# A change to a kernel

A Trainium2 kernel in raw Bass. Each change is traced through the code before it is run; then its result is given, and at the end why.

## The inputs

From the reference program:

~~~python
D_MODEL = 2048
BATCH = 1
SEQ = 256
DEPTH = 1
CHUNK = 64
D_MIX = D_MODEL
N_GROUPS = 4
GROUP_W = D_MIX // N_GROUPS
HEAD_DIM = 64
A_HEADS = GROUP_W // HEAD_DIM
A_HEAD_DIM = HEAD_DIM
A_LORA_W = 64
A_LORA_A = 64
A_LORA_G = 128
A_GN_EPS = A_HEAD_DIM * 1e-5
B_HEADS = GROUP_W // HEAD_DIM
B_HEAD_DIM = HEAD_DIM
IDX_HEADS = 4
IDX_DIM = 64
TOPK_MAX = 256
Q_BLOCK = 128
C_HEADS = GROUP_W // HEAD_DIM
C_HEAD_DIM = HEAD_DIM
LEFT_CHUNKS = 8
REL_CLIP = 256
D_HEADS = GROUP_W // HEAD_DIM
D_KEY_DIM = HEAD_DIM // 2
D_VAL_DIM = HEAD_DIM
RET_GN_EPS = 1e-5
D_FF = 256 * ((8 * D_MODEL // 3 + 255) // 256)
CONV_W = 3
LN_EPS = 1e-5
DEEPNORM_ALPHA = (2 * DEPTH) ** 0.25
DEEPNORM_BETA = (8 * DEPTH) ** -0.25
A_SPLITS = (GROUP_W, GROUP_W, GROUP_W, A_LORA_W, A_LORA_A, A_LORA_G)
B_SPLITS = (GROUP_W, B_HEAD_DIM, B_HEAD_DIM, IDX_HEADS * IDX_DIM, IDX_DIM, IDX_HEADS)
C_SPLITS = (GROUP_W, GROUP_W, GROUP_W)
A_COLS = sum(A_SPLITS)
B_COLS = sum(B_SPLITS)
def setup_inputs(seed: int = 0) -> dict:
    key = jax.random.key(seed)
    ks = iter(jax.random.split(key, 32))
    nrm = lambda shape, scale: jax.random.normal(next(ks), shape, F32) * scale
    L = DEPTH
    return {
        'x': nrm((BATCH, SEQ, D_MODEL), 1.0),
        'c': nrm((BATCH, D_MODEL), 1.0),
        'w_mod': nrm((L, D_MODEL, 6 * D_MODEL), 0.2 * D_MODEL ** -0.5),
        'b_mod': nrm((L, 6 * D_MODEL), 0.01),
        'w_in': nrm((L, D_MODEL, N_IN), D_MODEL ** -0.5),
        'rwkv_mu': jax.random.uniform(next(ks), (L, A_COLS), F32),
        'rwkv_w0': jax.random.uniform(next(ks), (L, GROUP_W), F32, -6.0, 1.0),
        'rwkv_w2': nrm((L, A_LORA_W, GROUP_W), 0.1 * A_LORA_W ** -0.5),
        'rwkv_a0': nrm((L, GROUP_W), 0.1),
        'rwkv_a2': nrm((L, A_LORA_A, GROUP_W), 0.1 * A_LORA_A ** -0.5),
        'rwkv_g2': nrm((L, A_LORA_G, GROUP_W), A_LORA_G ** -0.5),
        'rwkv_kk': 0.85 + nrm((L, GROUP_W), 0.05),
        'rwkv_ka': 1.0 + nrm((L, GROUP_W), 0.05),
        'rwkv_rk': nrm((L, A_HEADS, A_HEAD_DIM), 0.1),
        'rwkv_ln_g': 1.0 + nrm((L, GROUP_W), 0.02),
        'rwkv_ln_b': nrm((L, GROUP_W), 0.02),
        'chunk_rel_bias': nrm((L, C_HEADS, 2 * REL_CLIP + 1), 0.1),
        'w_out': nrm((L, D_MIX, D_MODEL), DEEPNORM_BETA * D_MIX ** -0.5),
        'ln1_g': 1.0 + nrm((L, D_MODEL), 0.02),
        'ln1_b': nrm((L, D_MODEL), 0.02),
        'w_up': nrm((L, D_MODEL, 2 * D_FF), D_MODEL ** -0.5),
        'conv_w': nrm((L, CONV_W, D_FF), CONV_W ** -0.5),
        'conv_b': nrm((L, D_FF), 0.02),
        'w_down': nrm((L, D_FF, D_MODEL), DEEPNORM_BETA * D_FF ** -0.5),
        'ln2_g': 1.0 + nrm((L, D_MODEL), 0.02),
        'ln2_b': nrm((L, D_MODEL), 0.02),
    }
def setup_inputs(seed=0):
    import zlib
    import numpy as np
    out = dict(_drawn_inputs(seed))
    spreads = {}
    factors = {'b_mod': 3.5,
     'rwkv_w2': 8.0,
     'rwkv_a0': 8.0,
     'rwkv_a2': 8.0,
     'rwkv_kk': 8.0,
     'rwkv_ka': 7.767,
     'rwkv_ln_g': 25.128,
     'rwkv_ln_b': 26.469,
     'chunk_rel_bias': 41.836,
     'ln1_g': 2.714,
     'ln1_b': 2.771,
     'conv_b': 8.0,
     'ln2_g': 22.997,
     'ln2_b': 22.07}
    for name, (base, spread) in spreads.items():
        noise = np.random.default_rng([zlib.crc32(name.encode()), seed]).standard_normal(out[name].shape)
        drawn = base * np.exp(spread * noise) if base else spread * noise
        out[name] = jnp.asarray(drawn.astype(out[name].dtype))
    for name, factor in factors.items():
        out[name] = (out[name] * factor).astype(out[name].dtype)
    return out
~~~

## The kernel

This version passes the check below. Parts that the changes do not touch are left out, as marked.

~~~python
import concourse.bass as bass
from concourse import mybir
from contextlib import ExitStack
D, T, P = 2048, 256, 128
KT = D // P
CHUNK, HD = 64, 64
GW = 512
HEADS = GW // HD
D_FF = 256 * ((8 * D // 3 + 255) // 256)
FT = D_FF // P
A_COLS, B_COLS, C_COLS, D_COLS = 3 * GW + 256, GW + 2 * HD + 4 * 64 + 64 + 4, 3 * GW, 2 * 256 + 2 * GW
B0, C0, D0 = A_COLS, A_COLS + B_COLS, A_COLS + B_COLS + C_COLS
# ... lines 13 to 18 left out
RING = 4
AHEAD = 3
FIRST_RING = 8
N_IN_BLOCKS, N_OUT_BLOCKS, N_UP, N_DOWN_BLOCKS = 12, 4, D_FF // 512, 4
CH_IN = KT // 2
CH_DOWN = FT // 2
N0_OUT = N_IN_BLOCKS * CH_IN
N0_UP = N0_OUT + N_OUT_BLOCKS * CH_IN
N0_DOWN = N0_UP + 2 * N_UP * CH_IN
N_ALL = N0_DOWN + N_DOWN_BLOCKS * CH_DOWN
MOD_W = 1024
MOD_PARTS = 6 * D // MOD_W
# ... lines 31 to 33 left out
SH1, SC1, GT1, SH2, SC2, GT2 = (16 * i for i in range(6))
# ... lines 35 to 37 left out
LEVELS = 6
# ... lines 39 to 41 left out
PR = dict(mu=0, w0=14, a0=18, kk=22, ka=26, rk=30, conv_b=34, conv2=34 + FT,
          conv0=128, conv1=128 + FT, ln1_g=128 + 2 * FT, ln1_b=128 + 2 * FT + 16)
# ... lines 44 to 53 left out
K_BLOCK, R_BLOCK, V_BLOCK, QI_BLOCK, LORA = 0, 1, 2, 3, "lora"
# ... lines 55 to 59 left out
        return (b, 4 * g, 4) if b == LORA else (b, 4 * g + 2 * (i in (1, 4, 6)), 2)
    if n < 4 * CH_IN:
        return QI_BLOCK, 4 * (n - GROUPS * GROUP_CHUNKS), 4
    b, j = divmod(n, CH_IN)
    return b, 2 * j, 2
DONE_IN = {23: K_BLOCK, 24: LORA, 26: R_BLOCK, 28: V_BLOCK, 32: QI_BLOCK} | \
# ... lines 66 to 72 stand in the diff
RW_TO = RW_FROM + UNITS * len(RW) // 2
AT_FROM = RW_TO + 2
MIX = [("indexer", i) for i in range(4)] + [("attention", i) for i in range(2 * (HEADS + 2))] + \
      [("retention", i) for i in range(5)] + [("norm", i) for i in range(2)]
FINISH = ["sa0", "state", "rhs1", "y1"]
def rw_stage(n, half):
    k = 2 * (n - RW_FROM) + half
    return (k // len(RW), RW[k % len(RW)]) if 0 <= k < UNITS * len(RW) else (None, "")
def finish_step(n, half):
    u, stage = rw_stage(n, half)
    if u and stage in FINISH:
        return u - 1, FINISH.index(stage)
# ... lines 85 to 108 left out
def step(names, name, u):
    return u * len(names) + names.index(name) + 1
def encoder_layer(nc, x, c, w_mod, b_mod, w_in, rwkv_mu, rwkv_w0, rwkv_w2, rwkv_a0, rwkv_a2, rwkv_g2,
                  rwkv_kk, rwkv_ka, rwkv_rk, rwkv_ln_g, rwkv_ln_b, chunk_rel_bias, w_out, ln1_g, ln1_b,
# ... lines 113 to 117 left out
    def sb(name, shape, off_kb, dt=f32):
        return nc.alloc_sbuf_tensor_at(name, shape, dt, offset=base + int(off_kb * 1024))
# ... lines 120 to 122 left out
    HH = sb("HH", [P, 2, KT, T], 48, f32r)
    HHI, HLO = HH[:, 0, :, :], HH[:, 1, :, :]
    LN2G, LN2B = sb("LN2G", [P, D], 48), sb("LN2B", [P, D], 56)
    GB2, ZT2 = sb("GB2", [P, D], 64), sb("ZT2", [P, 512], 76)
# ... lines 127 to 149 left out
    RH, SA = sb("RH", [P, P], 183), sb("SA", [P, P], 183.5)
    AR, BH, KH = sb("AR", [P, 2, 2, P], 184), sb("BH", [P, T], 186), sb("KH", [P, T], 187)
    RN, SQ = sb("RN", [P, 4, T], 188), sb("SQ", [P, 4, T], 154.25)
    PB, PTB = sb("PB", [P, 2, 384], 147), sb("PTB", [P, 2, 384], 150)
    SC, RL, SEL = sb("SC", [P, 384], 153), sb("RL", [P, 2, T], 154.5), sb("SEL", [P, 384], 156.5, bf16)
    STD, BIA = sb("STD", [P, 2, 384], 157.25), sb("BIA", [P, HEADS, T], 160.25)
    X0, X1 = sb("X0", [P, 2, D], 176), sb("X1", [P, 2, D], 176)
    YG = [sb(f"Y{g}", [P, 2, GW], 176 + 4 * i) for i, g in enumerate("ABCD")]
    YA, YD = YG[0], YG[3]
    XT, HTMP = sb("XT", [P, KT, T], 120), sb("HTMP", [P, 4, T], 172)
    XR, GB1 = sb("XR", [P, 2, D], 104), sb("GB1", [P, D], 120)
    BROW, ZT1 = sb("BROW", [P, 2, MOD_W], 128), sb("ZT1", [P, 512], 136)
    LN1G = sb("LN1G", [P, D], 168)
    LN1B = [sb("LN1B0", [P, D // 2], 193), sb("LN1B1", [P, D // 2], 201)]
    ACC2 = [sb("ACC2A", [P, MOD_W], 120), sb("ACC2B", [P, MOD_W], 164)]
    MODR2 = sb("MODR2", [P, RING, MOD_W], 144)
    CFT = sb("CFT", [P, CF_W], 192)
    PCOL, BMC, MC = sb("PCOL", [P, 256], 198), sb("BMC", [P, 96], 199), sb("MC", [P, 96], 199.5)
    SM = sb("SM", [P, 224], 199.875)
# ... lines 169 to 175 left out
    def pc(name, i=0):
        return PCOL[:, PR[name] + i:PR[name] + i + 1]
    def bc(ap, shape):
        return ap.unsqueeze(len(shape) - 1).broadcast_to(shape)
    IDENT, ONES, HEADS2, FLIP = cf("ident"), cf("ones"), cf("heads2"), cf("flip")
# ... lines 181 to 184 left out
    NM, SUM, REC = SM[:, 56:72], SM[:, 72:104], SM[:, 104:120]
# ... lines 186 to 188 left out
    BST, MV = SM[:, 56:104], SM[:, 104:112]
    SCG, SHB, CONV = SM[:, 120:136], SM[:, 136:152], SM[:, 152:168]
    with ExitStack() as ctx:
        def sem(name):
            return ctx.enter_context(nc.semaphore(name))
        GG = ctx.enter_context(nc.psum_tensor("G", [P, 4, 512], f32))
        MM = ctx.enter_context(nc.psum_tensor("M", [P, 4, 512], f32))
        G, M = [GG[:, i, :] for i in range(4)], [MM[:, i, :] for i in range(4)]
        raw_in = [sem(f"raw_in{i}") for i in range(RING)]
        mod_in = [sem(f"mod_in{i}") for i in range(FIRST_RING)]
        hi_done, lo_done = sem("hi_done"), sem("lo_done")
        w_used = sem("w_used")
        evac = [sem("evac_even"), sem("evac_odd")]
        mod_done, mod_sum, mod_col = sem("mod_done"), sem("mod_sum"), sem("mod_col")
        brow_in = sem("brow_in")
        c_in, cf_in, x_in, prow_in = sem("c_in"), sem("cf_in"), sem("x_in"), sem("prow_in")
# ... lines 205 to 211 stand in the diff
        lora_pe, prep_dve, prep_act = sem("lora_pe"), sem("prep_dve"), sem("prep_act")
        lnab_in, vw_act, vw_pe = sem("lnab_in"), sem("vw_act"), sem("vw_pe")
        centred, squared, var_sum, std_done = sem("centred"), sem("squared"), sem("var_sum"), sem("std_done")
        a_gate, a_done = sem("a_gate"), sem("a_done")
        ix_pe, ix_act, ix_dve, sel_done = sem("ix_pe"), sem("ix_act"), sem("ix_dve"), sem("sel_done")
        at_s, at_max, at_exp, at_turn, at_pt, at_pv, at_y = (sem("at_" + n) for n in
                                                            ("s", "max", "exp", "turn", "pt", "pv", "y"))
        ret_s, ret_m, ret_pv, ret_y, d_done = (sem("ret_" + n) for n in ("s", "m", "pv", "y", "done"))
        y_pe, y_hi, y_lo = sem("y_pe"), sem("y_hi"), sem("y_lo")
        gb_dve, gb_pe, gb_act = sem("gb_dve"), sem("gb_pe"), sem("gb_act")
        ln_var, ln_std, zn_done, zn_pe = sem("ln_var"), sem("ln_std"), sem("zn_done"), sem("zn_pe")
        x1_done = sem("x1_done")
        conv_cp, g_pre, g_sig = sem("conv_cp"), sem("g_pre"), sem("g_sig")
        g_low, g_sum, g_conv, g_mul = sem("g_low"), sem("g_sum"), sem("g_conv"), sem("g_mul")
        u_low, u_sum, f_prod, acc2_in = sem("u_low"), sem("u_sum"), sem("f_prod"), sem("acc2_in")
        f_hi, f_lo = sem("f_hi"), sem("f_lo")
        out_ready, out_sent, row0_done = [sem("out_ready0"), sem("out_ready1")], sem("out_sent"), sem("row0_done")
        dve_own, zeroed, evac_lora, rw_flip = sem("dve_own"), sem("zeroed"), sem("evac_lora"), sem("rw_flip")
# ... lines 230 to 233 left out
        EV1 = [EV0[0] + 4, EV0[1] + 4]
# ... lines 235 to 237 left out
        RAW_SHIFT = raw_count(N0_OUT) - 16 * (N0_OUT // RING + 1)
# ... lines 239 to 244 left out
        def pair(b):
            if b == V_BLOCK:
                return M[0], M[1]
            return (M[2],) if b == LORA else (G[2 * (b % 2)], G[2 * (b % 2) + 1])
        def out_pair(b):
            return G[2 * (b % 2)], G[2 * (b % 2) + 1]
        def down_pair(b):
            return M[2 * (b % 2)], M[2 * (b % 2) + 1]
        def wide(w, s):
            return w[:, s, :, :].rearrange("p k n -> p (k n)").rearrange("p (k n) -> p k n", k=4)
        def dup_views(dst, s):
            d, r = dst[:, s, :, :], RAW[:, s, :, :]
            two = lambda lo: r[:, :, lo:lo + 64].unsqueeze(2).broadcast_to((P, 2, 2, 64))
            return [(d[:, :, 0:128].rearrange("p k (a n) -> p k a n", a=2), two(0)),
                    (d[:, :, 128:256].rearrange("p k (a n) -> p k a n", a=2), two(128)),
                    (d[:, :, 256:320], r[:, :, 64:128]), (d[:, :, 320:324], r[:, :, 192:196])]
        block = ctx.enter_context(nc.Block())
        @block.sync
        def _(sp):
# ... lines 264 to 270 left out
            for g, name, src, n in [
# ... lines 272 to 275 left out
                    (1, "conv1", cw(1), FT), (1, "ln1_g", r128(ln1_g), KT), (1, "ln1_b", r128(ln1_b), KT)]:
                r = PR[name] - 128 * g
                sp.dma_start(PROW[r:r + n, g, :], src).then_inc(prow_in, 16)
# ... lines 279 to 281 left out
            cols = {K_BLOCK: [(GW, GW)], LORA: [(3 * GW, 256)], R_BLOCK: [(0, GW)], V_BLOCK: [(2 * GW, GW)],
# ... lines 283 to 289 left out
            for n in range(N0_OUT):
# ... lines 291 to 299 left out
                if n == FIRST_CHUNKS + 5:
                    sp.wait_ge(h_lo, KT)
# ... lines 302 to 312 left out
            with sp.Fori(0, N_OUT_BLOCKS) as b:
                for j in range(CH_IN):
                    sp.wait_ge(lo_done, b * CH_IN + (N0_OUT + j - RING + 1))
                    sp.dma_start(RAW[:, j % RING, :, :], wo[:, 2 * j:2 * j + 2, ds(b * 512, 512)])\
                      .then_inc(raw_in[j % RING], 16)
            with sp.Fori(0, N_UP) as i:
                for j in range(2 * CH_IN):
                    half, jj = divmod(j, CH_IN)
                    sp.wait_ge(lo_done, i * (2 * CH_IN) + (N0_UP + j - RING + 1))
# ... lines 322 to 335 left out
            for n in range(4):
                t, cols = n // 2, slice(n % 2 * (D // 2), (n % 2 + 1) * (D // 2))
                sp.wait_ge(out_ready[t], n % 2 + 1)
                sp.dma_start(ov[:, t, cols], X1[:, t, cols]).then_inc(out_sent, 16)
            sp.wait_ge(out_sent, 64)
        @block.gpsimd
        def _(pool):
# ... lines 343 to 376 left out
            pool.wait_ge(zn_pe, 8)
            pool.wait_ge(zn_done, 4)
            pool.wait_ge(h_lo, 2 * KT)
# ... lines 380 to 389 left out
            pool.dma_start(LN1G[:, :], ln1_g[0, :].partition_broadcast(P)).then_inc(lnp_in, 16)
# ... lines 391 to 394 left out
        def _(act):
            def split_hi(n):
                if n < WHOLE or n >= N_ALL:
                    return
                s = n % RING
                act.wait_ge(raw_in[s], raw_count(n))
                if n >= RING:
                    act.wait_ge(w_used, n - RING + 1)
                if n // CH_IN == 5:
                    for dst, src in dup_views(WHI, s):
                        ins = act.activation(dst, src, ACT.Copy)
                    ins.then_inc(hi_done, 1)
                else:
                    act.activation(WHI[:, s, :, :], RAW[:, s, :, :], ACT.Copy).then_inc(hi_done, 1)
            def split_hi_at(s, groups, n):
                act.wait_ge(raw_in[s], groups * 16 + (RAW_SHIFT + 16))
                act.wait_ge(w_used, n + (1 - RING))
                act.activation(WHI[:, s, :, :], RAW[:, s, :, :], ACT.Copy).then_inc(hi_done, 1)
            act.wait_ge(c_in, 16)
            act.activation(CSG, CCOL, ACT.Sigmoid).then_inc(silu_c, 1)
            act.activation(SM[:, 220:221], CCOL[:, 0:1], ACT.Copy).then_inc(hi_done, WHOLE)
            for g, (dst, n) in enumerate([(PCOL[:, 0:122], 122), (PCOL[:, 128:248], 120), (BMC[:, :], 96)]):
                act.wait_ge(pcol_pe, g + 1)
                act.activation(dst, M[g][:, 0:n], ACT.Copy).then_inc(pcol_done, 1)
            for r in range(8):
                act.wait_ge(xt_pe, r + 1)
                act.activation(XT[:, 2 * r:2 * r + 2, :], G[r % 4][:, :], ACT.Copy).then_inc(xt_act, 1)
            for n in range(AHEAD):
                split_hi(n)
            for kt in range(KT):
# ... lines 425 to 427 left out
                act.wait_ge(h_new, kt + 1)
                act.activation(HHI[:, kt, :], XT[:, kt, :], ACT.Copy).then_inc(h_hi, 1)
            def evac_in(b):
                act.wait_ge(w_used, DONE_AT[b])
                banks = pair(b)
                if b in A_TILES:
                    for i in range(2 * len(banks)):
                        j = A_TILES[b] + i
                        act.activation(PA[:, j, :], banks[i // 2][:, (i % 2) * T:(i % 2) * T + T],
                                       ACT.Copy, scale=OMU[:, j:j + 1]).then_inc(mixed, 1)
                    return
                e = evac[b % 2]
                if b == QI_BLOCK:
                    act.activation(BQI[:, :, :], banks[0][:, :], ACT.Copy).then_inc(e, 1)
                elif b in (4, 6):
                    for i in range(2):
                        act.activation((BQ if b == 4 else CQ)[:, 2 * i:2 * i + 2, :], banks[i][:, :], ACT.Copy,
                                       scale=HD ** -0.5).then_inc(e, 1)
                elif b == 5:
                    act.activation(BK[:, :, :], banks[0][:, :], ACT.Copy).then_inc(e, 1)
                    act.activation(VWT[0:68, :], banks[1][0:68, 0:T], ACT.Copy).then_inc(vw_act, 1)
                elif b == 7:
                    for i in range(2):
                        act.activation(CK[:, 2 * i:2 * i + 2, :], banks[i][:, :], ACT.Copy).then_inc(e, 1)
                elif b in (8, 10):
                    for i in range(2):
                        act.activation((CV if b == 8 else DV)[:, i, :], banks[i][:, :], ACT.Copy).then_inc(e, 1)
# ... lines 455 to 457 left out
            def setup(what):
# ... lines 459 to 468 left out
                elif what == "squares":
                    act.wait_ge(evac[0], EV[K_BLOCK])
                    for u in range(UNITS):
                        act.activation(SQ[:, u, :], PA[:, 4 + u, :], ACT.Square, scale=pc("kk", u)).then_inc(kn_sq, 1)
# ... lines 473 to 486 left out
            def rwkv(u, stage):
                def pe():
                    act.wait_ge(rw_pe, step(RW, stage, u))
                if stage == "turn":
# ... lines 491 to 493 left out
                    act.activation(BON.rearrange("p (c h) -> p c h", c=2)[:, :, 2 * u:2 * u + 2],
                                   M[3][:, 256:260], ACT.Copy).then_inc(rw_act, 1)
# ... lines 496 to 499 left out
                elif stage == "rhs0":
                    pe()
                    act.activation(RH[:, :], M[2][:, 0:128], ACT.Copy).then_inc(rw_act, 1)
                elif stage == "sa0":
                    pe()
                    act.activation(SA[:, :], M[3][:, 0:128], ACT.Copy).then_inc(rw_act, 1)
                elif stage == "state":
                    pe()
                    act.activation(YA[:, 0, u * P:(u + 1) * P], M[0][:, 0:128], ACT.Copy).then_inc(rw_act, 1)
                elif stage == "rhs1":
                    pe()
                    act.activation(RH[:, 0:64], M[2][:, 0:64], ACT.Copy)
                    act.activation(RH[:, 64:128], M[3][:, 0:64], ACT.Copy).then_inc(rw_act, 1)
                    if u + 1 < UNITS:
                        decays(u + 1)
                elif stage == "sa1":
                    pe()
                    act.activation(SA[:, :], M[0][:, 0:128], ACT.Copy).then_inc(rw_act, 1)
                elif stage == "y1":
                    pe()
                    act.activation(YA[:, 1, u * P:u * P + 64], M[2][:, 0:64], ACT.Copy)
                    act.activation(YA[:, 1, u * P + 64:(u + 1) * P], M[3][:, 0:64], ACT.Copy).then_inc(rw_act, 1)
# ... lines 522 to 534 left out
            def attention(g, h):
                if h < HEADS:
# ... lines 537 to 540 left out
                    for t, (a, b) in enumerate([(0, 128), (128, 384)]):
                        k = g * 16 + t * 8 + h
                        ins = act.activation(PB[:, i % 2, a:b], M[i % 2][:, a:b], ACT.Exp,
                                             bias=NM[:, 2 * h + t:2 * h + t + 1], accum_out=SUM[:, k:k + 1])
                    ins.then_inc(at_exp, 1)
                if 1 <= h <= HEADS:
# ... lines 547 to 550 left out
                    act.activation(PTB[:, i % 2, :], M[2][:, 0:384], ACT.Copy).then_inc(at_pt, 1)
            def retention(a):
                if a == 4:
                    act.wait_ge(ret_pv, HEADS)
                    for t in range(2):
                        act.activation(YD[:, t, :], M[2 + t][:, :], ACT.Copy).then_inc(ret_y, 1)
# ... lines 557 to 560 left out
            for n in range(FIRST_CHUNKS, N0_OUT):
                for half in range(2):
                    u, f = due
                    if f in (0, 1):
                        head_norm(f, YA[:, :, u * P:(u + 1) * P], YSU[:, :, :], slice(4 * u, 4 * u + 4), u + 1)
                    if half == 1:
                        split_hi(n + AHEAD)
# ... lines 568 to 583 left out
                if n == DONE_AT[5]:
                    act.wait_ge(vw_pe, 1)
                    act.activation(BVW[:, :, :], G[3][:, 256:512].rearrange("p (t n) -> p t n", t=2)[:, :, 0:68],
                                   ACT.Copy).then_inc(evac[1], 1)
                if n == 10 * CH_IN - 1:
                    act.wait_ge(a_done, 1)
                if n + 1 < N0_OUT and n + 1 in DONE_IN:
                    evac_in(DONE_IN[n + 1])
            def y_tiles(rs):
                for r in rs:
                    act.wait_ge(y_pe, r + 1)
                    act.activation(HHI[:, 2 * r:2 * r + 2, :], M[r % 4][:, :], ACT.Copy).then_inc(y_hi, 1)
# ... lines 596 to 598 left out
            y_tiles((4, 5))
            for n in range(N0_OUT, N0_OUT + 4):
                split_hi(n + AHEAD)
            y_tiles((6, 7))
            for n in range(N0_OUT + 4, N0_OUT + 6):
                split_hi(n + AHEAD)
# ... lines 605 to 619 stand in the diff
                act.wait_ge(f_prod, i + 1)
                act.activation(FHI[:, ds(i * 4, 4), :], GF[:, :, :], ACT.Copy).then_inc(f_hi, 1)
            def up_block(i, early=0):
                for j in range(2 * CH_IN):
                    if j >= early:
                        split_hi_at((j + AHEAD) % RING, i * (2 * CH_IN // RING) + (N0_UP + j + AHEAD) // RING,
                                    i * (2 * CH_IN) + (N0_UP + j + AHEAD))
                    if j == 1 and not early:
                        f_high(i - 1)
                    if j == CH_IN - 1:
                        act.wait_ge(w_used, i * (2 * CH_IN) + (N0_UP + CH_IN))
                        if not early:
                            act.wait_ge(u_sum, i)
                        act.activation(SF[:, :, :], GG[:, :, T:2 * T], ACT.Copy).then_inc(g_low, 1)
                    if j == CH_IN:
# ... lines 635 to 638 left out
                        for k in range(4):
                            act.activation(GF[:, k, :], SUMS[:, k, :], ACT.Identity,
                                           scale=CONV[:, 4 + k:5 + k], bias=CONV[:, k:k + 1]).then_inc(g_pre, 1)
# ... lines 642 to 644 left out
                    if j == 2 * CH_IN - 1:
                        act.wait_ge(g_mul, i + 1)
                        act.wait_ge(w_used, i * (2 * CH_IN) + (N0_UP + 2 * CH_IN))
                        act.activation(SF[:, :, :], MM[:, :, T:2 * T], ACT.Copy).then_inc(u_low, 1)
            up_block(0, len(EARLY))
            with act.Fori(1, N_UP) as i:
                up_block(i)
            for n in range(N0_DOWN, N_ALL):
                split_hi(n + AHEAD)
# ... lines 654 to 656 left out
                if n == N0_DOWN + 2:
                    act.wait_ge(w_used, N0_DOWN)
                    for nb in range(4):
                        act.activation(GB2[:, nb * 512:(nb + 1) * 512], G[nb][:, :], ACT.Identity, bias=ONES[:, 0:1]).then_inc(gb_act, 1)
            for t in range(2):
                act.wait_ge(ln_var, 3 + t)
                act.activation(MV[:, 4 * t + 2:4 * t + 3], MV[:, 4 * t + 1:4 * t + 2], ACT.Sqrt,
                               bias=EPS[:, 0:1]).then_inc(ln_std, 1)
        @block.vector
        def _(dve):
            own = [0, None]
            def mark(ins):
                own[0] += 1
                return ins.then_inc(dve_own, 1)
            def settle():
                dve.wait_ge(dve_own, own[0] if own[1] is None else own[1] + own[0])
            def split_lo(n):
                if n < WHOLE or n >= N_ALL:
                    return
                s = n % RING
                dve.wait_ge(hi_done, n + 1)
                if n // CH_IN == 5:
                    for (dst, src), (h, _) in zip(dup_views(WLO, s), dup_views(WHI, s)):
                        ins = dve.tensor_tensor(dst, src, h.bitcast(f32), ALU.subtract)
                    ins.then_inc(lo_done, 1)
                else:
                    dve.tensor_tensor(WLO[:, s, :, :], RAW[:, s, :, :], WHI[:, s, :, :].bitcast(f32),
                                          ALU.subtract).then_inc(lo_done, 1)
            def split_lo_at(s, n):
                dve.wait_ge(hi_done, n + 1)
                dve.tensor_tensor(WLO[:, s, :, :], RAW[:, s, :, :], WHI[:, s, :, :].bitcast(f32),
                                  ALU.subtract).then_inc(lo_done, 1)
            def mod_add(m, t):
# ... lines 690 to 697 left out
                else:
                    dve.wait_ge(mod_done, q)
                    ins = dve.scalar_tensor_tensor(a, w, ck, a, ALU.mult, ALU.add)
                ins.then_inc(mod_done, 1)
            def mod_cols(m):
                dve.wait_ge(mod_sum, m + 1)
                if m < GROUPS:
                    two = lambda a: a[:, 0:32].rearrange("p (s k) -> p s k", s=2)[:, :, 4 * m:4 * m + 4]
                    dve.tensor_tensor(two(MC), M[3][:, 0:8].rearrange("p (s k) -> p s k", s=2), two(BMC), ALU.add)\
                       .then_inc(mod_col, 1)
                    return
                at = slice(8 * m + 16, 8 * m + 24)
                dve.tensor_tensor(MC[:, at], M[3][:, 0:8], BMC[:, at], ALU.add)\
                   .then_inc(mod_col, 1)
# ... lines 712 to 715 left out
            settle()
            for t in range(KT):
                mod_add(0, t)
            dve.wait_ge(pcol_done, 3)
            mark(dve.tensor_scalar(OMU, PCOL[:, 0:14], -1.0, 1.0, ALU.mult, ALU.add))
            mark(dve.tensor_scalar(BMC[:, SC1:SH2], BMC[:, SC1:SH2], 1.0, None, ALU.add))
            mark(dve.tensor_scalar(BMC[:, SC2:96], BMC[:, SC2:96], 1.0, None, ALU.add))
            settle()
            def h_split(kt, done):
                dve.wait_ge(h_hi, done + kt + 1)
                src = HTMP[:, kt % 4, :] if done else XT[:, kt, :]
                dve.tensor_tensor(HLO[:, kt, :], src, HHI[:, kt, :].bitcast(f32), ALU.subtract).then_inc(h_lo, 1)
            dve.wait_ge(xt_act, 8)
            def h_new_tile(kt):
                dve.tensor_scalar(XT[:, kt, :], XT[:, kt, :], MC[:, SC1 + kt:SC1 + kt + 1],
                                  MC[:, SH1 + kt:SH1 + kt + 1], ALU.mult, ALU.add).then_inc(h_new, 1)
            for g in range(GROUPS):
                mod_add(g + 1, 0)
                mod_cols(g)
                dve.wait_ge(mod_col, g + 1)
# ... lines 736 to 738 left out
                for kt in range(4 * g, 4 * g + 4):
                    h_split(kt, 0)
                if g == 0:
                    for n in range(AHEAD):
                        split_lo(n)
                if g < GROUPS - 1:
                    for t in range(MODS_BESIDE_H, KT):
                        mod_add(g + 1, t)
                        if t % 2:
                            split_lo(g * GROUP_CHUNKS + t // 2 - 1 + AHEAD)
            def evac_in(b):
                e, banks = evac_lora if b == LORA else evac[b % 2], pair(b)
                if b in A_TILES:
                    for i in range(2 * len(banks)):
                        j = A_TILES[b] + i
                        dve.wait_ge(mixed, MIXED[b] + 2 * (i // 2) + 2)
                        dve.scalar_tensor_tensor(PA[:, j, 1:T], banks[i // 2][:, (i % 2) * T:(i % 2) * T + T - 1],
                                                 pc("mu", j), PA[:, j, 1:T], ALU.mult, ALU.add).then_inc(e, 1)
# ... lines 757 to 765 left out
            def setup(what):
# ... lines 767 to 771 left out
                elif what.startswith("inverse"):
                    settle()
# ... lines 774 to 803 left out
            def rwkv(u, stage):
                def done(ins):
# ... lines 806 to 841 left out
                elif stage.startswith("dx"):
                    pe()
                    last = stage == f"dx{LEVELS}"
# ... lines 845 to 871 left out
            def head_norm(part, y, squares, s, count, eps):
# ... lines 873 to 876 left out
                if part == 0:
# ... lines 878 to 881 left out
                    dve.tensor_tensor(yv, yv, spread(s1), ALU.add).then_inc(centred, 1)
                elif part == 1:
# ... lines 884 to 886 left out
                    dve.tensor_scalar(s2, s2, 1.0 / HD, eps, ALU.mult, ALU.add).then_inc(var_sum, 1)
# ... lines 888 to 920 left out
            def indexer(i):
                if i == 0:
                    dve.wait_ge(evac[1], EV[5])
# ... lines 924 to 932 left out
                dve.scalar_tensor_tensor(sc, RL[:, i % 2, 0:w], W4[:, i:i + 1],
                                         sc if h else CBT[:, CB["band"] + a:CB["band"] + a + w],
                                         ALU.mult, ALU.add).then_inc(ix_dve, 1)
# ... lines 936 to 983 left out
            for n in range(FIRST_CHUNKS, N0_OUT):
                for half in range(2):
# ... lines 986 to 1009 left out
                    if half == 1 and ld:
                        split_lo(n + AHEAD)
# ... lines 1012 to 1019 left out
                if n == N0_OUT - 2:
                    dve.wait_ge(brow_in, 16)
                    dve.wait_ge(mod_done, MODS_IN)
                    dve.tensor_tensor(ACC[0:1, :, :], ACC[0:1, :, :], BROW[0:1, :, :], ALU.add).then_inc(gb_dve, 1)
                if n + 1 < N0_OUT and n + 1 in DONE_IN:
                    evac_in(DONE_IN[n + 1])
            def y_tiles(rs):
                for r in rs:
                    dve.wait_ge(y_hi, r + 1)
                    dve.tensor_tensor(HLO[:, 2 * r:2 * r + 2, :].rearrange("p k n -> p (k n)"), M[r % 4][:, :],
                                      HHI[:, 2 * r:2 * r + 2, :].bitcast(f32).rearrange("p k n -> p (k n)"),
                                      ALU.subtract).then_inc(y_lo, 1)
            y_tiles(range(4))
            norm_d(2)
            evac_in(N_IN_BLOCKS - 1)
            settle()
# ... lines 1036 to 1049 stand in the diff
                        dve.wait_ge(row0_done, 1)
                    else:
                        dve.wait_ge(w_used, N0_OUT + (b + 1) * CH_IN)
                    mark(dve.tensor_tensor(ZT1[:, :], G[2 * (b % 2) + t][:, :], GB1[:, at], ALU.mult))
                    settle()
# ... lines 1055 to 1092 stand in the diff
            h_split(KT - 1, KT)
            OWN_UP = 4
            n_own = own[0]
            def f_product(i):
                dve.wait_ge(u_sum, i + 1)
                dve.wait_ge(g_mul, i + 1)
                dve.tensor_tensor(GF[:, :, :], SUMS[:, :, :], GF[:, :, :], ALU.mult).then_inc(f_prod, 1)
            def f_low(i):
                dve.wait_ge(f_hi, i + 1)
                dve.tensor_tensor(FLO[:, ds(i * 4, 4), :], GF[:, :, :], FHI[:, ds(i * 4, 4), :].bitcast(f32),
                                  ALU.subtract).then_inc(f_lo, 1)
            def up_block(i, mods, early=0):
                own[0], own[1] = n_own, i * OWN_UP
                for j in range(2 * CH_IN):
                    if j >= early:
                        split_lo_at((j + AHEAD) % RING, i * (2 * CH_IN) + (N0_UP + j + AHEAD))
# ... lines 1109 to 1112 left out
                    if mods and j % 2:
# ... lines 1114 to 1118 left out
                        dve.scalar_tensor_tensor(a, MODR2[:, k % RING, :], CC4[:, k // 2:k // 2 + 1], a,
                                                 ALU.mult, ALU.add).then_inc(mod_done, 1)
                    if j == 0:
# ... lines 1122 to 1126 left out
                        for k, name in enumerate(("conv_b", "conv2", "conv1", "conv0")):
                            ins = dve.tensor_copy(CONV[:, 4 * k:4 * k + 4], PCOL[:, ds(i * 4 + PR[name], 4)])
                        ins.then_inc(conv_cp, 1)
                    if j == CH_IN - 1:
# ... lines 1131 to 1133 left out
                        dve.tensor_tensor(SUMS[:, :, :], GG[:, :, 0:T], SF[:, :, :], ALU.add).then_inc(g_sum, 1)
                    if j == CH_IN:
                        dve.wait_ge(conv_cp, i + 1)
                        for k in range(4):
                            dve.wait_ge(g_pre, i * 4 + (k + 1))
                            mark(dve.scalar_tensor_tensor(GF[:, k, 1:T], SUMS[:, k, 0:T - 1], CONV[:, 8 + k:9 + k],
                                                          GF[:, k, 1:T], ALU.mult, ALU.add))
                    if j == CH_IN + 1:
                        settle()
                        for k in range(4):
                            dve.scalar_tensor_tensor(GF[:, k, 2:T], SUMS[:, k, 0:T - 2], CONV[:, 12 + k:13 + k],
                                                     GF[:, k, 2:T], ALU.mult, ALU.add).then_inc(g_conv, 1)
# ... lines 1146 to 1148 left out
                    if j == 2 * CH_IN - 1:
                        dve.wait_ge(u_low, i + 1)
                        dve.tensor_tensor(SUMS[:, :, :], MM[:, :, 0:T], SF[:, :, :], ALU.add).then_inc(u_sum, 1)
# ... lines 1152 to 1159 left out
            def x1_affine(k):
                n, t = k // 2 % 4, k % 2
                cols = slice(n * 512, (n + 1) * 512)
                if k < 8:
                    dve.tensor_tensor(X1[:, t, cols], X1[:, t, cols], LN1G[:, cols], ALU.mult).then_inc(x1_done, 1)
# ... lines 1165 to 1169 left out
            for b in range(N_DOWN_BLOCKS):
# ... lines 1171 to 1185 left out
                for t in range(2):
# ... lines 1187 to 1194 left out
                    mark(dve.bn_stats(BST[:, t * 24 + b * 6:t * 24 + b * 6 + 6], X1[:, t, at])) if b >= 2 else \
                        dve.bn_stats(BST[:, t * 24 + b * 6:t * 24 + b * 6 + 6], X1[:, t, at]).then_inc(evac[b % 2], 1)
            settle()
            dve.wait_ge(evac[1], EV1[1] + 2)
            dve.wait_ge(evac[0], EV1[0] + 2)
# ... lines 1200 to 1203 left out
            dve.wait_ge(ln_var, 4)
            halves = [slice(0, D // 2), slice(D // 2, D)]
            for t in (0, 1):
                for n in range(2):
                    x1 = X1[:, t, halves[n]]
                    mark(dve.scalar_tensor_tensor(x1, x1, mean(t), LN2G[:, halves[n]], ALU.subtract, ALU.mult))
                    if t == 0 and n == 0:
                        for tt in range(2):
                            dve.wait_ge(ln_std, 3 + tt)
# ... lines 1213 to 1217 left out
        def _(pe):
# ... lines 1219 to 1243 left out
            for g, n in enumerate((122, 120, 96)):
                pe.transpose(M[g][:, 0:n], PROW[0:n, g, :], IDENT[0:n, 0:n]).then_inc(pcol_pe, 1)
# ... lines 1246 to 1253 left out
            def first_parts(ms):
                for m in ms:
                    pe.wait_ge(mod_done, (m + 1) * KT)
                    if m:
                        pe.wait_ge(mod_col, m)
                    mod_reduce(m)
            def w_in_half(n, half):
                b, kt, kts = chunk_at(n)
                s, banks = n % RING, pair(b)
                if half == 0:
                    if n < WHOLE:
# ... lines 1265 to 1267 left out
                        pe.wait_ge(h_new, kt + kts)
                    else:
                        pe.wait_ge(lo_done, n + 1)
                        pe.wait_ge(h_lo, KT)
                        if kt == 0:
                            pe.wait_ge(evac[b % 2], EV[b - 2])
# ... lines 1274 to 1291 left out
                first, last = kt == 0, kt == KT - 1
# ... lines 1293 to 1305 left out
            def setup(what):
                if what == "lora":
                    pe.wait_ge(kn_sqrt, 2)
                    pe.wait_ge(evac[0], EV[V_BLOCK])
# ... lines 1310 to 1317 left out
                elif what == "norms":
                    pe.wait_ge(mod_col, 4)
# ... lines 1320 to 1437 left out
            def attention(g, h):
# ... lines 1439 to 1467 left out
                if h >= 2:
# ... lines 1469 to 1471 left out
                    if hh % 4 == 0:
                        pe.wait_ge(at_y, i // 4) if i else pe.wait_ge(mod_col, 8)
# ... lines 1474 to 1479 left out
            def retention(a):
                if a == 0:
# ... lines 1482 to 1484 left out
                    pe.wait_ge(evac[0], EV[10])
                    pe.wait_ge(evac[1], EV[9])
# ... lines 1487 to 1503 left out
            for n in range(N0_OUT):
                if n <= FIRST_CHUNKS and n % GROUP_CHUNKS == 0:
                    first_parts((n // GROUP_CHUNKS,))
                for half in range(2):
# ... lines 1508 to 1514 left out
                    if (n, half) in turns:
# ... lines 1516 to 1519 left out
                        pe.wait_ge(mod_col, m)
# ... lines 1521 to 1542 left out
            def y_tiles(rs):
                for r in rs:
                    if r >= 4:
                        pe.wait_ge(y_lo, r - 3)
                    for q in range(4):
                        kt, t = 2 * r + q // 2, q % 2
                        y = YG[kt // 4][:, t, (kt % 4) * P:(kt % 4 + 1) * P]
                        ins = pe.transpose(M[r % 4][:, q * P:(q + 1) * P], y, IDENT)
                    ins.then_inc(y_pe, 1)
            def w_out_chunks(b, js):
                for j in js:
                    if j == 0:
                        pe.wait_ge(evac[b % 2], EV0[b % 2] + 2 * (b // 2))
                    if b == 0:
                        pe.wait_ge(y_lo, j + 1)
                    pe.wait_ge(lo_done, N0_OUT + b * CH_IN + j + 1)
                    for kk in range(2):
                        kt = 2 * j + kk
                        ins = tm(j % RING, kk, kt, out_pair(b), kt == 0, kt == KT - 1)
                    ins.then_inc(w_used, 1)
# ... lines 1563 to 1565 left out
            w_out_chunks(0, range(4))
            pe.wait_ge(d_done, 1)
            y_tiles((6, 7))
            w_out_chunks(0, (4, 5))
            pe.wait_ge(y_lo, 8)
            pe.wait_ge(gb_dve, 1)
# ... lines 1572 to 1580 stand in the diff
                        ins = tm(j % RING, kk, kt, out_pair(N_OUT_BLOCKS - 1), False, kt == KT - 1, ts=[t])
                    if t == 1:
                        ins.then_inc(w_used, 1)
# ... lines 1584 to 1600 stand in the diff
                    both = banks[i].rearrange("p (a n) -> p a n", a=2)
                    mm(both, wh, HH[:, :, kt, :], start=kt == 0)
                    ins = mm(both[:, 1, :], wl, HHI[:, kt, :], stop=kt == KT - 1)
                return ins
            def up_block(i, first=False):
                for half in range(2):
                    if not first:
                        pe.wait_ge((g_sum, u_sum)[half], i)
                    for j in range(CH_IN):
                        if first:
                            pe.wait_ge(h_lo, KT + 2 * j + 2 if half == 0 else 2 * KT)
                        pe.wait_ge(lo_done, i * (2 * CH_IN) + (N0_UP + half * CH_IN + j + 1))
# ... lines 1613 to 1615 left out
                        if first and half == 0 and j < 3:
                            x_tiles(5 + j)
# ... lines 1618 to 1625 left out
            def down_chunk(i, bb, j, ts=range(2)):
# ... lines 1627 to 1630 left out
                for kk in range(2):
                    kt = 2 * j + kk
                    ins = tm(n % RING, kk, kt, down_pair(bb), kt == 0, kt == FT - 1, FHI, FLO, ts)
                return ins
            for b in range(N_DOWN_BLOCKS):
                i, bb = divmod(b, 2)
                if i:
                    pe.wait_ge(evac[bb], EV1[bb] + 2)
# ... lines 1639 to 1698 left out
~~~

## The check

Each version is built for the chip and then run in the instruction-level simulator with its race detector on. The run must end, and the outputs must be finite and agree with the reference within bounds. A version can fail by a data race, a semaphore race, a deadlock, NaN or inf, wrong values, a read of memory that it has not written, or a refusal by the build. The simulator fills memory that was never written with NaN and refuses most reads of bytes that still belong to an earlier tile.

## Change 1, to the kernel above

~~~diff
--- before.py
+++ after.py
@@ -66,7 +66,8 @@
           {CH_IN * (b + 1): b for b in range(4, N_IN_BLOCKS)}
 DONE_AT = {b: n for n, b in DONE_IN.items()}
 MIXED = {K_BLOCK: 0, LORA: 4, R_BLOCK: 6, V_BLOCK: 10}
-EARLY = [11, 15]
+EARLY = [10, 14]
+ROW1_OUT = RING
 SETUP = {(23, 1): "squares", (24, 1): "norms", (25, 0): "inverse 0", (25, 1): "inverse 1", (26, 1): "inverse 2",
          (27, 1): "inverse 3", (29, 1): "lora", (30, 1): "cumulate", (31, 1): "hats"}
 RW_FROM = 33
@@ -205,7 +206,7 @@
         late_in, lnp_in, ln2_in, bias_in = sem("late_in"), sem("lnp_in"), sem("ln2_in"), sem("bias_in")
         pcol_pe, pcol_done, silu_c = sem("pcol_pe"), sem("pcol_done"), sem("silu_c")
         xt_pe, xt_act = sem("xt_pe"), sem("xt_act")
-        h_new, h_hi, h_lo = sem("h_new"), sem("h_hi"), sem("h_lo")
+        h_new, h_hi, h_lo, h_odd = sem("h_new"), sem("h_hi"), sem("h_lo"), sem("h_odd")
         mixed, gates = sem("mixed"), sem("gates")
         kn_sq, kn_pe, kn_sqrt = sem("kn_sq"), sem("kn_pe"), sem("kn_sqrt")
         rw_pe, rw_act, rw_dve = sem("rw_pe"), sem("rw_act"), sem("rw_dve")
@@ -605,15 +606,26 @@
             for nb in range(4):
                 act.wait_ge(gb_pe, nb + 1)
                 act.activation(GB1[:, nb * 512:(nb + 1) * 512], M[nb][:, :], ACT.Identity, bias=ONES[:, 0:1]).then_inc(gb_act, 1)
-            for n in range(N0_OUT + 6, N0_UP):
+            for n in range(N0_OUT + 6, N0_UP - AHEAD):
                 split_hi(n + AHEAD)
             for t in range(2):
                 act.wait_ge(ln_var, t + 1)
                 act.activation(MV[:, 4 * t + 2:4 * t + 3], MV[:, 4 * t + 1:4 * t + 2], ACT.Sqrt,
                                bias=EPS[:, 0:1]).then_inc(ln_std, 1)
-            for kt in range(KT):
-                act.wait_ge(h_new, KT + kt + 1)
+                if t == 0:
+                    for n in range(N0_UP, N0_UP + AHEAD):
+                        split_hi(n)
+            act.wait_ge(h_new, KT + 1)
+            for kt in range(0, KT, 2):
+                act.wait_ge(zn_pe, kt // 2 + 1)
+                if kt >= 4:
+                    act.wait_ge(h_lo, KT + kt - 2)
+                act.activation(HTMP[:, (kt + 1) % 4, :], M[kt // 2 % 4][:, T:2 * T], ACT.Identity,
+                               scale=SCG[:, kt + 1:kt + 2], bias=SHB[:, kt + 1:kt + 2]).then_inc(h_odd, 1)
+                act.wait_ge(h_new, KT + kt // 2 + 1)
                 act.activation(HHI[:, kt, :], HTMP[:, kt % 4, :], ACT.Copy).then_inc(h_hi, 1)
+                act.wait_ge(h_odd, kt // 2 + 1)
+                act.activation(HHI[:, kt + 1, :], HTMP[:, (kt + 1) % 4, :], ACT.Copy).then_inc(h_hi, 1)
                 if kt in EARLY:
                     split_hi(N0_UP + AHEAD + EARLY.index(kt))
             def f_high(i):
@@ -1036,14 +1048,31 @@
             dve.wait_ge(evac[1], EV[11])
             dve.tensor_tensor(YD[:, :, :], YD[:, :, :], DG[:, :, :], ALU.mult).then_inc(d_done, 1)
             y_tiles((4, 5))
+            def layer_stats(t):
+                dve.bn_aggr(MV[:, 4 * t:4 * t + 2], BST[:, 24 * t:24 * t + 24]).then_inc(ln_var, 1)
+            def normalise(t, cols):
+                return dve.tensor_scalar(X1[:, t, cols], X1[:, t, cols], MV[:, 4 * t:4 * t + 1],
+                                         MV[:, 4 * t + 3:4 * t + 4], ALU.subtract, ALU.mult)
+            def row_std(t):
+                dve.wait_ge(ln_std, t + 1)
+                mark(dve.reciprocal(MV[:, 4 * t + 3:4 * t + 4], MV[:, 4 * t + 2:4 * t + 3]))
+                settle()
+                for half in range(2):
+                    normalise(t, slice(half * D // 2, (half + 1) * D // 2)).then_inc(zn_done, 1)
             for b in range(N_OUT_BLOCKS):
                 last = b == N_OUT_BLOCKS - 1
-                for j in range(CH_IN - last):
+                for j in range(CH_IN - AHEAD * last):
                     split_lo(N0_OUT + b * CH_IN + j + AHEAD)
                     if b == 0 and j == 3:
                         y_tiles((6, 7))
                 dve.wait_ge(gb_act, 4)
                 dve.wait_ge(lnp_in, 32)
+                if last:
+                    dve.wait_ge(mod_col, 8)
+                    mark(dve.tensor_tensor(SCG, PCOL[:, PR["ln1_g"]:PR["ln1_g"] + KT], MC[:, SC2:SC2 + KT], ALU.mult))
+                    mark(dve.tensor_tensor(SHB, PCOL[:, PR["ln1_b"]:PR["ln1_b"] + KT], MC[:, SC2:SC2 + KT], ALU.mult))
+                    settle()
+                    mark(dve.tensor_tensor(SHB, SHB, MC[:, SH2:SH2 + KT], ALU.add))
                 at = slice(b * 512, (b + 1) * 512)
                 for t in range(2):
                     if last and t == 0:
@@ -1055,38 +1084,24 @@
                     mark(dve.scalar_tensor_tensor(X1[:, t, at], XR[:, t, at], ALPHA, ZT1[:, :], ALU.mult, ALU.add))
                     settle()
                     dve.bn_stats(BST[:, t * 24 + b * 6:t * 24 + b * 6 + 6], X1[:, t, at]).then_inc(evac[b % 2], 1)
-            def layer_stats(t):
-                dve.bn_aggr(MV[:, 4 * t:4 * t + 2], BST[:, 24 * t:24 * t + 24]).then_inc(ln_var, 1)
-            def normalise(t, cols):
-                return dve.tensor_scalar(X1[:, t, cols], X1[:, t, cols], MV[:, 4 * t:4 * t + 1],
-                                         MV[:, 4 * t + 3:4 * t + 4], ALU.subtract, ALU.mult)
-            dve.wait_ge(evac[0], EV1[0])
-            dve.wait_ge(evac[1], EV1[1])
-            for t in range(2):
-                layer_stats(t)
-            dve.wait_ge(mod_col, 8)
-            mark(dve.tensor_tensor(SCG, PCOL[:, PR["ln1_g"]:PR["ln1_g"] + KT], MC[:, SC2:SC2 + KT], ALU.mult))
-            mark(dve.tensor_tensor(SHB, PCOL[:, PR["ln1_b"]:PR["ln1_b"] + KT], MC[:, SC2:SC2 + KT], ALU.mult))
-            settle()
-            mark(dve.tensor_tensor(SHB, SHB, MC[:, SH2:SH2 + KT], ALU.add))
-            for t in range(2):
-                dve.wait_ge(ln_std, t + 1)
-                mark(dve.reciprocal(MV[:, 4 * t + 3:4 * t + 4], MV[:, 4 * t + 2:4 * t + 3]))
-            settle()
-            for half in range(2):
-                for t in range(2):
-                    normalise(t, slice(half * D // 2, (half + 1) * D // 2)).then_inc(zn_done, 1)
-            for kt in range(KT):
-                if kt % 2 == 0:
-                    dve.wait_ge(zn_pe, kt // 2 + 1)
+                    if last:
+                        dve.wait_ge(evac[0], EV1[0])
+                        dve.wait_ge(evac[1], EV1[1] - 1 + t)
+                        layer_stats(t)
+                        if t == 0:
+                            split_lo(N0_UP)
+                        row_std(t)
+            for kt in range(0, KT, 2):
+                dve.wait_ge(zn_pe, kt // 2 + 1)
                 if kt >= 4:
                     dve.wait_ge(h_lo, KT + kt - 3)
-                dve.tensor_scalar(HTMP[:, kt % 4, :], M[kt // 2 % 4][:, (kt % 2) * T:(kt % 2) * T + T],
+                dve.tensor_scalar(HTMP[:, kt % 4, :], M[kt // 2 % 4][:, 0:T],
                                   SCG[:, kt:kt + 1], SHB[:, kt:kt + 1], ALU.mult, ALU.add).then_inc(h_new, 1)
                 if kt >= 2:
                     h_split(kt - 2, KT)
-                if kt == 5:
-                    split_lo(N0_UP + AHEAD - 1)
+                    h_split(kt - 1, KT)
+                if kt in (2, 6):
+                    split_lo(N0_UP + 1 + kt // 6)
                 if kt in EARLY:
                     split_lo(N0_UP + AHEAD + EARLY.index(kt))
             h_split(KT - 2, KT)
@@ -1572,9 +1587,9 @@
             gate_rows(M, [ACC[:, 0, :], ACC[:, 1, :]])
             w_out_chunks(0, (6, 7))
             for b in range(1, N_OUT_BLOCKS):
-                w_out_chunks(b, range(CH_IN - 2 * (b == N_OUT_BLOCKS - 1)))
+                w_out_chunks(b, range(CH_IN - ROW1_OUT * (b == N_OUT_BLOCKS - 1)))
             for t in range(2):
-                for j in range(CH_IN - 2, CH_IN):
+                for j in range(CH_IN - ROW1_OUT, CH_IN):
                     pe.wait_ge(lo_done, N0_UP - CH_IN + j + 1)
                     for kk in range(2):
                         kt = 2 * j + kk
@@ -1584,17 +1599,23 @@
                 if t == 0:
                     ins.then_inc(row0_done, 1)
             pe.wait_ge(gb_act, 4)
-            def x_tiles(r):
-                pe.wait_ge(zn_done, 2 + 2 * (r // 4))
+            def x_tiles(r, ts=range(2)):
+                pe.wait_ge(zn_done, ts[-1] * 2 + 1 + r // 4)
                 if r >= 4:
-                    pe.wait_ge(h_new, KT + 2 * (r - 3))
-                for q in range(4):
-                    kt, t = 2 * r + q // 2, q % 2
-                    ins = pe.transpose(M[r % 4][:, q * P:(q + 1) * P], X1[:, t, kt * P:(kt + 1) * P], IDENT)
-                ins.then_inc(zn_pe, 1)
+                    pe.wait_ge(h_new, KT + r - 3)
+                    pe.wait_ge(h_odd, r - 3)
+                for kt in (2 * r, 2 * r + 1):
+                    for t in ts:
+                        q = kt % 2 * 2 + t
+                        ins = pe.transpose(M[r % 4][:, q * P:(q + 1) * P], X1[:, t, kt * P:(kt + 1) * P], IDENT)
+                if ts[-1] == 1:
+                    ins.then_inc(zn_pe, 1)
+            for r in range(4):
+                x_tiles(r, [0])
             pe.wait_ge(evac[1], EV1[1])
-            for r in range(5):
-                x_tiles(r)
+            for r in range(4):
+                x_tiles(r, [1])
+            x_tiles(4)
             def wide_fm(s, kk, kt, banks):
                 for i in range(4):
                     wh, wl = (w[:, s, kk, i * P:(i + 1) * P] for w in (WHI, WLO))
~~~

### Trace

1. Hunks in order.
- `EARLY` becomes [10, 14]; new `ROW1_OUT = RING` = 4.
- New semaphore `h_odd`.
- ScalarE: the `split_hi` loop ends at `N0_UP - AHEAD`; chunks `N0_UP`..`N0_UP+2` move behind the first Sqrt. The h loop steps by two, and ScalarE computes odd tiles from `M[kt // 2 % 4][:, T:2 * T]` into `HTMP`, with `SCG` and `SHB`, counting on `h_odd`.
- VectorE: the last out block splits `CH_IN - AHEAD` chunks; `SCG` and `SHB` move into block 3; new `row_std`.
- VectorE: statistics and normalise run per row t; the h loop does even tiles only, from `M[...][:, 0:T]`; the `split_lo` points move.
- TensorE: the last 4 chunks of block 3 run row by row.
- TensorE: `x_tiles(r, ts)` is split by row, with new counts on `zn_done`, `h_new`, `h_odd`.

2. Constants. KT = 16, CH_IN = 8, N0_OUT = 96, N0_UP = 128, T = 256. `M[i]` is `MM[:, i, :]`, 512 fp32 values per partition, which is 2 KiB: one bank each.

3. Is the split order kept? ScalarE's loop runs n = 102..124, so chunks 105..127; then 128, 129, 130 after Sqrt t=0; then 131 at kt=10 and 132 at kt=14. VectorE in block 3 runs j = 0..4, chunks 123..127; then 128 after `layer_stats(0)`; kt=2 gives 128+1+0 = 129; kt=6 gives 130; kt=10 gives 131; kt=14 gives 132. Both sequences are gapless, so `hi_done` and `lo_done` keep their meaning.

4. Do the ring slots deadlock? Chunks 124..127 sit in slots 0..3, four slots for four chunks held over two rows. `w_used` rises only at t == 1, to 125..128. `split_hi(127)` waits `w_used >= 124`, met by `w_out_chunks(3, range(4))` (chunks 120..123). `split_hi(128)` waits `w_used >= 125`, given by row 1, j=4, which needs only `lo_done >= 125`. TensorE's row 1 waits on nothing from the layer norm. The DMA of chunk 130 waits `lo_done >= 127`, which is met. VectorE's `split_lo(128)` waits `hi_done >= 129`; ScalarE reaches it after `ln_var >= 1`, which VectorE has issued just before. ScalarE then splits 129 and 130 (`w_used` 126, 127) without needing `lo_done` beyond 127. No cycle here.

5. Are the `evac` counts right? Block b adds 2 to `evac[b % 2]`, so `EV1 = EV0 + 4` is the count after all four blocks. At b=3, t=0, `evac[1]` stands at EV0+2+1 = EV1[1]−1, which matches `EV1[1] - 1 + t`; at t=1 it is EV1[1]. `bn_aggr` therefore reads finished `bn_stats` output. Row 0 reads G[2] after `row0_done` while TensorE writes row 1 into G[3], by the index `2 * (b % 2) + t`; the body of `tm` is left out.

6. Is `zn_done` read correctly? The new order is t0 half0 = 1, t0 half1 = 2, t1 half0 = 3, t1 half1 = 4. `x_tiles(r, [0])` with r < 4 waits 1 and reads columns below 1024 of row 0. `x_tiles(r, [1])` waits 3. `x_tiles(4..7)` wait 2+1+1 = 4. All match. `reciprocal` follows `ln_std >= t+1` and is settled before `normalise`. The mean is covered through `ln_var` and `ln_std`.

7. Are `SCG` and `SHB` ready for ScalarE? They are written in block 3 after `mod_col >= 8`. The final add is marked and settled by the `settle()` after the ZT1 product. ScalarE waits `h_new >= KT + 1`, the first even tile, which VectorE issues later. They lie at `SM[:, 120:152]`, clear of `BST` and `MV`. The earlier `mod_col >= 8` wait is also made by TensorE in attention, well before this point. An Identity activation from PSUM with pointer scale and bias is within what the Trainium skill, "ScalarE: Activation LUTs", describes.

8. Are the `HTMP` slots safe? ScalarE writes slot (kt+1)%4, last held by tile kt−3. Its `h_split` brings `h_lo` to KT+kt−2, the value waited for. At kt=4 that is 18, from `h_split(1)`, which VectorE issues in its trip kt=2. VectorE's wait KT+kt−3 covers tile kt−4. ScalarE's own read of its odd tile waits on `h_odd`. `h_hi` stays in tile order. After the loop, `h_split(14)` and `h_split(15)` complete 32, the count that `pool.wait_ge(h_lo, 2 * KT)` needs.

9. Is bank reuse by TensorE ordered? `x_tiles(4)` overwrites M[0] after `h_new >= 17` and `h_odd >= 1`, both readers of the first fill. `x_tiles(7)` waits 20 and 4, the readers at kt=6. `x_tiles(5 + j)` follows up chunk j, which needs `h_lo >= 18 + 2j` and `lo_done >= 129 + j`. At j=2 these are 22 and 131, both issued in VectorE's trip kt=6, which needs only `zn_pe >= 4`. VectorE's kt=10 needs `zn_pe >= 6` from `x_tiles(5)`, and kt=14 needs 8 from `x_tiles(7)`. Progress holds.

10. Do the two readers of one bank overlap? At kt=0 VectorE waits `zn_pe >= 1` and reads M[0][:, 0:256]. ScalarE first passes `act.wait_ge(h_new, KT + 1)`, so its read of M[0][:, 256:512] comes after VectorE's. This trip is ordered.

11. At kt=2 both engines read M[1]. ScalarE's waits so far: `zn_pe >= 2`, `h_new >= 17`, `h_odd >= 1`; the `h_lo` wait applies only from kt=4. Its read of `M[1][:, T:2 * T]` is issued before `act.wait_ge(h_new, KT + kt // 2 + 1)`, the wait for 18. VectorE waits only `zn_pe >= 2` before reading `M[1][:, 0:T]`; its wait on `h_hi` in `h_split(0)` comes after that read and covers only ScalarE's trip kt=0. No semaphore runs between the two reads in either direction. Both cover all 128 partitions. The Trainium skill, "PSUM — Partial Sum Buffer", states that two different engines on one bank and quadrant collide, read against read included and on disjoint columns too. This is an unordered pair on one bank.

12. Later trips. At kt=4 ScalarE waits `h_lo >= 18`, which VectorE raises at the end of its trip kt=2; VectorE then goes on to read M[2] after `h_lo >= 17`. Both are released by nearly the same event, so their reads of M[2] are unordered and likely close in time. At kt=14 ScalarE waits 28, from VectorE's trip kt=12, and both then read M[3]. Seven of eight trips have this shape. Before the change VectorE alone read these banks, and `y_tiles` chains its two readers through `y_hi`.

13. Weighing. Counts, slots and progress close in steps 3 to 9, so no deadlock or wrong value is expected from them. The fault of steps 11 and 12 is missing order in the printed waits, present on every schedule, first at kt=2 on M[1]. The check counts a PSUM bank conflict as a data race, so the forecast is a race report there. The remaining doubt is that the addresses are disjoint and both accesses are reads, so the report depends on the detector working by bank.

Verdict before the run: it fails with a data race (chance of passing: 25 in 100).

### Result

The version failed with a data race.

~~~text
PsumBankConflict: PSUM bank conflict (core 0): Activation READ(M) and the earlier DVE READ(M) both use PSUM bank 5, partitions 0-31, and nothing orders them: the earlier instruction is DVE instruction #709 and engine Activation is only synchronized with DVE instructions through #708.
Prior Instruction I-4079 : DVE TensorScalarPtr wait:S[zn_pe]>=2 out=[dt.float32@HTMP_119_set+512:[[1024, 128], [1, 256]]] in=[dt.float32@M_set+512:[[2048, 128], [1, 256]], dt.float32@SM_134_set+122:[[224, 128], [1, 1]], dt.float32@SM_134_set+138:[[224, 128], [1, 1]]] op0=AluOpType.mult reverse0=False op1=AluOpType.add reverse1=False apply_transpose=False is_tensor_scalar_addr=False is_scalar_tensor_tensor=False is_tensor_tensor_scan=False negate_second_output=False  update:S[h_new]++1
Current Instruction I-2073 : ACT Activation wait:S[zn_pe]>=2 out=[dt.float32@HTMP_119_set+768:[[1024, 128], [1, 256]]] in=[dt.float32@M_set+768:[[2048, 128], [1, 256]], dt.float32@SM_134_set+139:[[224, 128], [1, 1]], dt.float32@SM_134_set+123:[[224, 128], [1, 1]], 0] func=ActivationFunctionType.Identity  update:S[h_odd]++1
~~~

## Trying a fix

Step 11 found this fault. DVE #709 is the kt=2 read of `M[1][:, 0:T]`; the Activation reads `M[1][:, T:2 * T]` in bank 5, synchronized only through #708. Moving ScalarE's per-trip `h_new` wait before its read supplies the order, also for step 12's later trips.

~~~diff
--- before.py
+++ after.py
@@ -621,7 +621,7 @@
                 if kt >= 4:
                     act.wait_ge(h_lo, KT + kt - 2)
+                act.wait_ge(h_new, KT + kt // 2 + 1)
                 act.activation(HTMP[:, (kt + 1) % 4, :], M[kt // 2 % 4][:, T:2 * T], ACT.Identity,
                                scale=SCG[:, kt + 1:kt + 2], bias=SHB[:, kt + 1:kt + 2]).then_inc(h_odd, 1)
-                act.wait_ge(h_new, KT + kt // 2 + 1)
                 act.activation(HHI[:, kt, :], HTMP[:, kt % 4, :], ACT.Copy).then_inc(h_hi, 1)
                 act.wait_ge(h_odd, kt // 2 + 1)
~~~

`h_new` at KT + kt // 2 + 1 is raised by VectorE's read of the same bank, so ScalarE's read follows it in all eight trips. VectorE reaches a bank again only after TensorE refills it behind `h_odd`. No cycle appears: before that increment VectorE needs only `zn_pe` and splits of earlier trips. Counts and space stay unchanged. The remaining risk is a second fault in the changed row order or in a left-out line. Chance of passing: 87 in 100.

The patched version passed the check.

The pass confirms that the unordered pair was the fault and that no second one lay behind it in this check; the patched version was not run on a chip. The patch cures it: ScalarE gives up its odd read beside VectorE's even read of the same bank, which the bank does not allow. The printed code offers another place: VectorE could wait for `h_odd` to reach kt // 2 + 1 before its read, from kt=2 on; this was not run. The later trips' waits were not tested alone.

## Why change 1 failed

The rule comes from the Trainium skill, "PSUM — Partial Sum Buffer": two engines must not use one bank and quadrant at once. Before the change VectorE read both halves of each fill itself, in queue order; the change gave ScalarE one half.

On a chip the run would go wrong when the reads overlap in time: that page reports status 1004 and mostly wrong read data (not run).

The trace in hindsight. Step 11 decided it. The result settles step 13's doubt: the detector works by bank and reports two reads of disjoint columns. Step 12's later trips have the same shape; the patched version orders them too, and none was run alone.

False words, without effect on the verdict:
- Step 4, "which needs only `lo_done >= 125`" and "without needing `lo_done` beyond 127": `w_used` 125 follows row 0, whose j=7 waits `lo_done >= 128`.
- Step 9, trip kt=6 "needs only `zn_pe >= 4`": it also waits `h_lo >= 19`, `h_hi >= 22` and `hi_done >= 131`.
- Step 12, "at the end of its trip kt=2": `split_lo(129)` follows.

Steps 4, 5 and 9 rested on left-out lines: the `w_up` DMAs, `raw_count`, `EV0`, `tm`.

To carry over. When a change shares the evacuation of PSUM between ScalarE and VectorE, map each read to its bank and quadrant, and check on every trip, not only the first, that a semaphore orders the two engines or that they use different banks or different quadrants. Disjoint columns and read-only access do not separate them.
